# A change to a kernel

A Trainium2 kernel in Tile. Each change is traced through the code before it is run; then its result is given, and at the end why.

## The inputs

From the reference program:

~~~python
D_MODEL = 1024
BATCH = 1
SEQ = 1024
DEPTH = 1
HEAD_DIM = 64
N_HEADS_DIL = 8
N_HEADS_FOX = 8
D_DIL = N_HEADS_DIL * HEAD_DIM
D_FOX = N_HEADS_FOX * HEAD_DIM
D_MIX = D_DIL + D_FOX
D_IN = 3 * D_DIL + 3 * D_FOX + N_HEADS_FOX
DILATED_BRANCHES = ((128, 1), (512, 4), (2048, 16))
SEG = 128
BLOCK_Q = 128
N_BUCKETS = 32
MAX_DISTANCE = 2048
N_GROUPS = 4
EXPERTS_PER_GROUP = 8
N_EXPERTS = N_GROUPS * EXPERTS_PER_GROUP
TOP_K_IN_GROUP = 2
D_EXPERT = 256
EPS = 1e-6
SCALE = HEAD_DIM ** -0.5
NEG_INF = -1e30
kernel_name = "hymba_dilated_fox_hmoe_layer"
_drawn_inputs = setup_inputs
def setup_inputs(seed: int = 0) -> dict:
    key = jax.random.key(seed)
    ks = jax.random.split(key, 20)
    f32 = jnp.float32
    nrm = lambda k, shape, s: jax.random.normal(k, shape, f32) * s
    return {
        "x": nrm(ks[0], (BATCH, SEQ, D_MODEL), 1.0),
        "w_in": nrm(ks[1], (DEPTH, D_MODEL, D_IN), D_MODEL ** -0.5),
        "b_forget": 2.0 + nrm(ks[2], (DEPTH, N_HEADS_FOX), 0.5),
        "attn_norm": 1.0 + nrm(ks[3], (DEPTH, D_MODEL), 0.02),
        "out_norm_dil": 1.0 + nrm(ks[4], (DEPTH, D_DIL), 0.02),
        "out_norm_fox": 1.0 + nrm(ks[5], (DEPTH, D_FOX), 0.02),
        "w_out": nrm(ks[6], (DEPTH, D_MIX, D_MODEL), D_MIX ** -0.5),
        "ffn_norm": 1.0 + nrm(ks[7], (DEPTH, D_MODEL), 0.02),
        "w_router_group": nrm(ks[8], (DEPTH, D_MODEL, N_GROUPS), D_MODEL ** -0.5),
        "b_router_group": nrm(ks[9], (DEPTH, N_GROUPS), 0.01),
        "w_router_expert": nrm(ks[10], (DEPTH, D_MODEL, N_EXPERTS), D_MODEL ** -0.5),
        "b_router_expert": nrm(ks[11], (DEPTH, N_EXPERTS), 0.01),
        "w_expert_gate": nrm(ks[12], (DEPTH, N_EXPERTS, D_MODEL, D_EXPERT), D_MODEL ** -0.5),
        "w_expert_up": nrm(ks[13], (DEPTH, N_EXPERTS, D_MODEL, D_EXPERT), D_MODEL ** -0.5),
        "w_expert_down": nrm(ks[14], (DEPTH, N_EXPERTS, D_EXPERT, D_MODEL), D_EXPERT ** -0.5),
        "rel_bias": nrm(ks[15], (N_BUCKETS, N_HEADS_DIL), 0.5),
        "final_norm": 1.0 + nrm(ks[16], (D_MODEL,), 0.02),
    }
def setup_inputs(seed=0):
    import zlib
    import numpy as np
    out = dict(_drawn_inputs(seed))
    spreads = {}
    factors = {'out_norm_dil': 3.134,
     'out_norm_fox': 3.173,
     'ffn_norm': 2.757,
     'b_router_group': 6.914,
     'b_router_expert': 4.002,
     'final_norm': 2.867}
    for name, (base, spread) in spreads.items():
        noise = np.random.default_rng([zlib.crc32(name.encode()), seed]).standard_normal(out[name].shape)
        drawn = base * np.exp(spread * noise) if base else spread * noise
        out[name] = __import__('jax').numpy.asarray(drawn.astype(out[name].dtype))
    for name, factor in factors.items():
        out[name] = (out[name] * factor).astype(out[name].dtype)
    return out
~~~

## The kernel

This version passes the check below. Parts that the changes do not touch are left out, as marked.

~~~python
import math
from contextlib import ExitStack
import numpy as np
import concourse.bass as bass
import concourse.tile as tile
from concourse import mybir
from concourse._compat import with_exitstack
from concourse.masks import make_identity
F32 = mybir.dt.float32
F32R = mybir.dt.float32r
BF = mybir.dt.bfloat16
I32 = mybir.dt.int32
AF = mybir.ActivationFunctionType
ALU = mybir.AluOpType
AX = mybir.AxisListType
PSUM = bass.MemoryType.PSUM
DRAM = bass.MemoryType.DRAM
P = 128
T = 1024
D = 1024
NT = T // P
KT = D // P
NE = 32
FE = 256
EPS = 1e-6
NEG = -1e30
BIG = 3e38
RW = 1152
RC = 288
NR = 8
FIX1 = 1
GA = 0
KS = 1
GQ = lambda nc: nc.gpsimd
NW = 0
DV = 0
HS, HQ = 1, 1
EC, PL = 1, ()
LH = 0
S1 = 1
AHD = ("r2 r3", "r4 r5", "s0 r6 r7", "r8 d6", "d0 d1", "d2 d3", "r9", "d4 d5")
LATE = ("r10",)
FIX2 = 1
XF = (0, 0, 1, 1, 0, 0, 1, 2)
FSE, FSO = 25, 25
BT = 8
ORD = ((0, 1, 2, 3), (1, 2, 3, 0))
F7 = 41
NK = 3
SP = 1
# ... lines 51 to 53 left out
AHEAD = 4
ND = 7
EV = 0
OOB = 4 * T
@with_exitstack
def hymba_layer(ctx, tc, x, w_in, b_forget, attn_norm, out_norm_dil, out_norm_fox, w_out, ffn_norm,
# ... lines 60 to 64 left out
    dram = ctx.enter_context(tc.tile_pool(name="dram", bufs=1, space=DRAM))
    const = ctx.enter_context(tc.tile_pool(name="const", bufs=1))
    bigp = ctx.enter_context(tc.tile_pool(name="bigp", bufs=4))
    ps = ctx.enter_context(tc.tile_pool(name="ps", bufs=1, space=PSUM))
    def bank(tag, bufs):
        return ps.tile([P, 512], F32, tag=tag, name=tag, bufs=bufs)
    b_s = lambda: bank("s", 3)
    b_pt = lambda: bank("pt", 2)
    b_pv = lambda: bank("pv", 1)
    b_pj = lambda: bank("pj", 2)
    R_d = dram.tile([8, RW], F32, name="R_d")
    G_d = dram.tile([8, P, RW], F32, name="G_d")
    C_d = dram.tile([8, T], F32, name="C_d")
    O_d = dram.tile([T, D], F32, name="O_d")
    XD_d = dram.tile([T, D], F32, name="XD_d")
    X2_d = dram.tile([T, D + 4], F32, name="X2_d")
    Y_d = dram.tile([2 * T, D], F32, name="Y_d")
    def bc_rows(src, n):
        return bass.AP(tensor=src.tensor, offset=src.offset, ap=[[0, P], [1, n]])
    def split(hi, lo, src, eng=None):
        ins = nc.scalar.activation(hi, src, AF.Copy)
        (eng or nc.vector).tensor_tensor(lo, src, hi, op=ALU.subtract)
        return ins
    warm = const.tile([P, 1], F32, name="warm")
    nc.vector.memset(warm, 1.0)
    nc.scalar.activation(warm, warm, AF.Sqrt)
    ident = const.tile([P, P], F32, name="ident")
    make_identity(nc, ident)
    identb = const.tile([P, P], BF, name="identb")
    nc.vector.tensor_copy(identb, ident)
    maskb = const.tile([P, P], BF, name="maskb")
    tri = const.tile([P, P], F32, name="tri")
    ones = const.tile([P, P], F32, name="ones")
    onesb = const.tile([P, P], BF, name="onesb")
    stri = const.tile([P, P], BF, name="stri")
    jp = const.tile([P, P], F32, name="jp")
# ... lines 101 to 103 left out
    nc.vector.tensor_scalar(stri, jp, 0.0, None, op0=ALU.is_gt)
    nc.vector.memset(ones, 1.0)
    nc.vector.memset(onesb, 1.0)
    zeros = const.tile([P, P], F32, name="zeros")
    nc.vector.memset(zeros, 0.0)
    ssg = const.tile([P, 2, 4, NT], F32, name="ssg")
    rso = const.tile([P, 2, NT], F32, name="rso")
    hT = [bigp.tile([P, 4, T], F32R, tag="big", name=f"hT{i}") for i in range(4)]
    hTh = lambda kt: hT[kt // 4][:, kt % 4, :]
    hTl = lambda kt: hT[2 + kt // 4][:, kt % 4, :]
    wp = ctx.enter_context(tc.tile_pool(name="wst", bufs=1))
    raw_d, want = {}, []
    queued = []
    def hold(d, ins):
        tc.add_manual_dep(d.ins, ins.name,
                          mybir.DependencyInfo(mybir.DependencyClass.Sync, mybir.DependencyReason.DATA),
                          reason="bounded DMA backlog")
    def wload(dst, src, behind=None):
        d = nc.sync.dma_start(dst, src)
        queued.append(d.ins)
        if len(queued) > AHEAD:
            hold(d, queued[-1 - AHEAD])
        if behind is not None:
            hold(d, behind)
    NRING = 9
    def expert(i):
        q, c = divmod(i, 4)
        return 2 * q + (0, 16, 17, 1)[c]
    half = lambda tag: wp.tile([P, 2, 4, FE], F32, tag=tag, name="ring", bufs=2)
    ring = []
    def load_r(n, behind=None):
        if n >= 2 * NE:
            return
        i, h = divmod(n, 2)
        e = expert(i)
        for i, w in enumerate((w_gate, w_up)):
            wload(ring[n % NRING][:, i], w[e][h * 512:(h + 1) * 512, :].rearrange("(k p) f -> p k f", p=P), behind)
    with ExitStack() as actx:
        ap = actx.enter_context(tc.tile_pool(name="attn", bufs=1))
        gain = wp.tile([P, D], F32, tag="q2", name="gain", bufs=2)
        xpair = []
        def load_x(t):
            if t % 2 == 0:
                xpair.append(wp.tile([P, 2, D], F32, tag="q1", name="xt", bufs=2))
            xt = xpair[-1][:, t % 2]
            nc.sync.dma_start(xt, x[t * P:(t + 1) * P, :])
            return xt
        def norm_in(t, xt):
            sq = ap.tile([P, D], F32, tag="on", name="sq", bufs=1)
            ss = ap.tile([P, 1], F32, tag="nm", name="ss", bufs=8)
            nc.scalar.activation(sq, xt, AF.Square, accum_out=ss)
            rs = ap.tile([P, 1], F32, tag="nm", name="rs", bufs=8)
# ... lines 156 to 158 left out
            h = ap.tile([P, D], F32, tag="prob", name="h", bufs=4)
# ... lines 160 to 167 left out
        def bias_table():
            rb = ap.tile([P, P], F32, tag="pth", name="rb", bufs=3)
# ... lines 170 to 172 left out
            at = ap.tile([4, P], F32, tag="pth", name="at", bufs=3)
            nc.gpsimd.iota(at, pattern=[[1, P]], base=0, channel_multiplier=-32, allow_small_or_imprecise_dtypes=True)
            rn = ap.tile([4, P], F32, tag="pth", name="rn", bufs=3)
            nc.vector.tensor_scalar(rn, at, 0.0, NEG, op0=ALU.is_ge, op1=ALU.mult)
            nc.vector.scalar_tensor_tensor(rn, at, 8.0, rn, op0=ALU.is_lt, op1=ALU.mult)
            oh = ap.tile([P, 3, RC], F32, tag="prob", name="oh", bufs=4)
            nc.sync.dma_start(oh, onehot[0:P])
            on = ap.tile([4, 3, RC], F32, tag="prob", name="on", bufs=4)
            nc.sync.dma_start(on, onehot[P:P + 4])
            L = wp.tile([P, 3, RC], F32, tag="q1", name="L", bufs=2)
            M = ap.tile([P, RC], F32, tag="on", name="M", bufs=1)
# ... lines 184 to 198 left out
        def load_w(c0, cn, kts=KT, k0=0, spare=False, eng=None, extra=0):
            raw = wp.tile([P, kts, cn + extra], F32, tag="wraw", name="wraw", bufs=2)
# ... lines 201 to 205 left out
            if spare:
                hi = ap.tile([P, kts, cn], F32R, tag="bias", name="whi", bufs=2)
                lo = ap.tile([P, kts, cn], F32R, tag="bias", name="wlo", bufs=2)
            else:
                hl = wp.tile([P, 2, kts, cn], F32R, tag="whl", name="whl", bufs=2)
# ... lines 211 to 213 left out
        lf = ap.tile([P, 8, NT], F32, name="lf")
        bfb = ap.tile([P, 8], F32, name="bfb")
        nc.sync.dma_start(bfb, bc_rows(b_forget, 8))
        def forget_sum():
            tmp = ap.tile([P, 8, NT], F32, name="ftmp")
# ... lines 219 to 225 left out
            lfa = ap.tile([P, 8, NT], F32, name="lfa")
# ... lines 227 to 232 left out
            nct = ap.tile([64, P], F32, tag="prob", name="nct", bufs=4)
            nc.vector.tensor_scalar(nct, bk[:64, :P], -1.0, None, op0=ALU.mult)
            nc.sync.dma_start(C_d.rearrange("h (t j) -> (h t) j", j=P), nct)
        def load_v(quad):
            c0 = (1024 if quad < 2 else 2560) + (quad % 2) * 256
            return [load_w(c0, 256, 4, k0, extra=0 if quad else 8) for k0 in (0, 4)]
# ... lines 239 to 253 left out
        def new_v():
            return ap.tile([P, NT, 4, P], F32R, tag="vq", name="vq")
        def q_cols(pair):
            fox, j = divmod(pair, 4)
            return fox * 1536 + j * P
        def proj_qk(pair, wq=None):
            qb = q_cols(pair)
            both = [wp.tile([P, 2, T], F32R, tag=n, name=n, bufs=2) for n in ("q1", "q2", "k2")]
# ... lines 262 to 285 left out
        def load_bias(pair, hd):
            fox, j = divmod(pair, 4)
            h = 2 * j + hd
            bias = ap.tile([P, T], F32, tag="bias", name="bias", bufs=2)
            if fox:
                nc.sync.dma_start(bias, bass.AP(tensor=C_d.tensor, offset=C_d.offset + h * T, ap=[[0, P], [1, T]]))
            else:
                nc.sync.dma_start(G_d[h], bass.AP(tensor=R_d.tensor, offset=R_d.offset + h * RW, ap=[[0, P], [1, RW]]))
                nc.sync.dma_start(bias, bass.AP(tensor=G_d.tensor, offset=G_d.offset + h * P * RW + 127,
                                                ap=[[RW - 1, P], [1, T]]))
            return bias
        def scores(pr, fox, qk, bias, den, hd, st):
            q1, q2, k2 = qk
            for qq in range(2):
# ... lines 300 to 302 left out
                pt_ = ap.tile([P, T], F32, tag="prob", name="prob", bufs=4)
                nm = None
                for c0, n in ([(0, 384), (384, 256)] if qi == 4 else [(c, min(512, nk - c)) for c in range(0, nk, 512)]):
# ... lines 306 to 313 left out
                    nm2 = ap.tile([P, 1], F32, tag="nm", name="nm", bufs=8)
# ... lines 315 to 324 left out
        def values(pr, vq, vh, oT, hd, st):
            def trans_q(jj, qq, tp):
                diag = jj == st
                for kk in range(2):
                    kb = 2 * jj + kk
                    if diag and kk == 1:
                        if qq == 0:
                            continue
                        o = 256
                    else:
                        o = kk * 256 + qq * P
                    nc.tensor.transpose(tp[:, o:o + P], pr[qq][:, kb * P:(kb + 1) * P], ident)
            def trans(jj, tp=None):
                diag = jj == st
                if tp is None:
                    tp = b_pt()
                    trans_q(jj, 0, tp)
                trans_q(jj, 1, tp)
                n = 384 if diag else 512
                pth = ap.tile([P, 512], F32R, tag="pth", name="pth", bufs=3)
                ptl = ap.tile([P, 512], F32R, tag="ptl", name="ptl", bufs=3)
                split(pth[:, :n], ptl[:, :n], tp[:, :n])
                return pth, ptl
# ... lines 348 to 371 left out
            ol = ap.tile([64, 256], F32, tag="ol", name="ol", bufs=2)
            nc.scalar.activation(ol, pv[64:128, :256], AF.Copy)
            nc.vector.tensor_tensor(oT[hd * 64:hd * 64 + 64, st * 256:(st + 1) * 256], pv[0:64, :256], ol, op=ALU.add)
        def finish_pair(pair, oT, den):
            rden = ap.tile([P, NT, 2], F32, tag="rden", name="rden", bufs=2)
            nc.vector.reciprocal(rden, den)
            on = ap.tile([P, NT, 2, 64], F32, tag="on", name="on", bufs=1)
# ... lines 379 to 389 left out
            for t in range(NT):
                sc = ap.tile([P, P], F32, tag="sc", name="sc", bufs=2)
# ... lines 392 to 400 left out
        def load_wo(half):
            for k in range(4):
                raw = wp.tile([P, D], F32, tag="wraw", name="woraw", bufs=2)
                r0 = (half * 4 + k) * P
                nc.sync.dma_start(raw, w_out[r0:r0 + P, :])
                hi, lo, g = wo[2 * half][:, k, :], wo[2 * half + 1][:, k, :], gO[:, half, k:k + 1]
                nc.scalar.activation(hi, raw, AF.Copy, scale=g)
                nc.vector.scalar_tensor_tensor(lo, raw, g, hi.bitcast(F32), op0=ALU.mult, op1=ALU.subtract)
        def out_dil():
            load_wo(0)
            nxt = None
            xts_ = [wp.tile([P, 2, D], F32, tag=tag, name="xtd", bufs=2) for tag in ("q2", "k2")]
            ohl = wp.tile([P, 2, 2, 512], F32R, tag="q1", name="odhl", bufs=2)
            for t in range(NT + 1):
                cur = nxt
                if t < NT:
                    rows = slice(t * P, (t + 1) * P)
                    ot = wp.tile([P, 512], F32, tag="wraw", name="otd", bufs=2)
# ... lines 419 to 461 left out
        for i, _ in enumerate(g0):
# ... lines 463 to 465 left out
        gT = const.tile([P, KT], F32, name="gT")
        nc.sync.dma_start(gT, ffn_norm.rearrange("o (k p) -> p (o k)", p=P))
        gO = const.tile([P, 2, 4], F32, name="gO")
# ... lines 469 to 471 left out
        first, last = ORD[0][0], ORD[1][3]
# ... lines 473 to 475 left out
        def run_fill(upto):
            nonlocal fdone
            while fill is not None and fdone < upto:
                fdone += 1
                next(fill, None)
        def values_of(u, pr):
            p, hd, st = u
            if st == first and hd == 0:
                oTs[p] = ap.tile([P, T], F32, tag="oT", name="oT", bufs=1)
            yield from values(pr, vqs[p // 2], (p % 2) * 2 + hd, oTs[p], hd, st)
            if st == last and hd == 1:
                finish_pair(p, oTs[p], dens[p])
        nfill, fsteps, steps = 0, 1, 0
        pend = None
        for u in units + [None]:
            sc = iter(())
            if u is not None:
                p, hd, st = u
                if hd == 0 and st == first:
                    run_fill(999)
                    dens[p] = ap.tile([P, NT, 2], F32, tag="den", name="den", bufs=2)
# ... lines 497 to 521 left out
            if u is not None and hd == 0 and st == first:
# ... lines 523 to 531 left out
                else:
                    wo = [bigp.tile([P, 4, D], F32R, tag="big", name=f"wo{i}") for i in range(4)]
                    fill, nfill, fsteps = out_dil(), 24, F7
        run_fill(999)
    mw = ctx.enter_context(tc.tile_pool(name="mw", bufs=1))
    rdp = ctx.enter_context(tc.tile_pool(name="rdp", bufs=1))
    def row(name, i):
        pool, tag = ((mw, "row"), (wp, "wraw"))[i % 2]
        return pool.tile([P, D + 4], F32, tag=tag, name=name, bufs=2)
    big_pair = lambda name: bigp.tile([P, 2, 2, 4, FE], F32, tag="big", name=name)
    big_gw = lambda name: bigp.tile([P, 2, 2, 2, 512], F32R, tag="big", name=name)
    pairA = big_pair("rpairA")
    gws = [big_gw("gw0")]
    rdx_ = bigp.tile([P, 2, 2, D], F32, tag="big", name="rdx")
# ... lines 546 to 551 left out
    def load_d(e, behind=None):
        if e % ND < 4:
            rd = rdp.tile([P, 2, D], F32, tag="rd", name="rd", bufs=4)
        else:
            rd = rdx[e % ND - 4]
        wload(rd, w_down[expert(e)].rearrange("(k p) f -> p k f", p=P), behind)
        raw_d[e] = rd
    def split_quarter(raw, m, eng=None):
        w, q = gws[m // 2 % 2][:, m % 2], m % 2
        src = raw[:, :, 2 * q:2 * q + 2, :].rearrange("p i k f -> p k i f")
        hi, lo = (w[:, i].rearrange("p k (i f) -> p k i f", f=FE) for i in range(2))
        split(hi, lo, src, eng)
    def split_half(n, eng=None, load=True):
        if n < 2 * NE:
            for q in range(2):
                split_quarter(ring[n % NRING], 2 * n + q, (nc.gpsimd, None)[q] if eng == 'mix' else eng)
            if n and load:
                want.append(n + NRING)
                while len(want) > (LAG if n >= LAG0 else 0):
                    load_r(want.pop(0))
    def gather(xg, src_ix):
        return nc.gpsimd.indirect_dma_start(out=xg, out_offset=None, in_=X2_d[:, :],
                                     in_offset=bass.IndirectOffsetOnAxis(ap=src_ix, axis=0),
                                     bounds_check=T - 1, oob_is_err=False)
    def trans_x(xg):
        tps = []
        for g in range(2):
            tp = b_pt()
            for j in range(4):
                kt = 4 * g + j
                nc.tensor.transpose(tp[:, j * P:(j + 1) * P], xg[:, kt * P:(kt + 1) * P], ident)
            tps.append(tp)
        return tps
    def evac_x(tp, j, g):
        side = j % 3 == 1
        xt = [x_[g][:, :, 0::3] if side else x_[g][:, :, 1:3] for x_ in (xh, xl)]
        src = lambda k: tp[:, k * P:(k + 1) * P].rearrange("p (b c) -> p b c", b=2)
        for k in range(4):
            nc.scalar.activation(xt[0][:, k], src(k), AF.Copy, scale=gT[:, 4 * g + k:4 * g + k + 1])
        for k in range(4):
            nc.vector.scalar_tensor_tensor(xt[1][:, k], src(k), gT[:, 4 * g + k:4 * g + k + 1], xt[0][:, k].bitcast(F32),
                                           op0=ALU.mult, op1=ALU.subtract)
    def after(*ins):
        st = ExitStack()
        for i in ins:
            st.enter_context(tc.issue_after(i))
        return st
    dstM = const.tile([P, 3, 8], I32, name="dstM")
    srcM = const.tile([P, 3, 8], I32, name="srcM")
    srcF = const.tile([P, 3, 2], I32, name="srcF")
    eqA = const.tile([P, 2, 8], F32, name="eqA")
    L = mw.tile([P, NT, 40], F32, name="Lg")
    mx = mw.tile([P, NT, 2, 8], F32, name="mx")
    with tc.tile_pool(name="p4", bufs=1) as p4:
        rraw = rdp.tile([P, KT, 40], F32, tag="rd", name="rraw", bufs=4)
        nc.sync.dma_start(rraw[:, :, 0:4], w_rg.rearrange("(k p) c -> p k c", p=P))
        nc.vector.memset(rraw[:, :, 4:8], 0.0)
        nc.sync.dma_start(rraw[:, :, 8:40], w_re.rearrange("(k p) c -> p k c", p=P))
        nc.vector.tensor_tensor(rraw, rraw, gT[:, :, None].to_broadcast([P, KT, 40]), op=ALU.mult)
        wr = p4.tile([P, KT, 80], F32R, name="wr")
        nc.vector.tensor_copy(wr[:, :, 0:40], rraw)
        nc.vector.tensor_tensor(wr[:, :, 40:80], rraw, wr[:, :, 0:40], op=ALU.subtract)
        fold = tri[0:80, 0:40]
        nc.vector.tensor_scalar(fold, jp[0:80, 0:40], -40.0, None, op0=ALU.is_equal)
        nc.vector.scalar_tensor_tensor(fold, jp[0:80, 0:40], 0.0, fold, op0=ALU.is_equal, op1=ALU.add)
        br = p4.tile([P, 40], F32, name="br")
        nc.vector.memset(br[:, 4:8], -BIG)
        nc.sync.dma_start(br[:, 0:4], bc_rows(b_rg, 4))
        nc.sync.dma_start(br[:, 8:40], bc_rows(b_re, 32))
        io = const.tile([P, P], F32, name="io")
        nc.gpsimd.iota(io, pattern=[[1, P]], base=0, channel_multiplier=0, allow_small_or_imprecise_dtypes=True)
        dst1 = p4.tile([P, NT, 2], F32, name="dst1")
        nc.gpsimd.iota(dst1, pattern=[[2 * P, NT], [1, 2]], base=-OOB, channel_multiplier=2,
                       allow_small_or_imprecise_dtypes=True)
        table = b_pv()
        acc = const.tile([P, NT + 1, NE], BF, name="acc")
        nc.vector.memset(acc[:, 0, :], 0.0)
        sgn = p4.tile([P, NE], F32, name="sgn")
        nc.vector.memset(sgn, 1.0)
        for down_ in (slice(1, 16, 2), slice(16, 32, 2)):
            nc.vector.memset(acc[0:1, 0, down_], 1.0 - P)
            nc.vector.memset(sgn[:, down_], -1.0)
        tm = p4.tile([P, 2, 8], F32, name="tm")
        nc.vector.memset(tm, 0.0)
        E_k = const.tile([P, NT, 2], F32, name="E_k")
        POS = const.tile([P, NT, 2], F32, name="POS")
        VALS = const.tile([P, NT, 2, 2], F32R, name="VALS")
        rs2 = p4.tile([P, NT], F32, name="rs2")
        rms2 = p4.tile([P, NT], F32, name="rms2")
        def load_o(g):
            ot = rdp.tile([P, 4, 512], F32, tag="rd", name="ot", bufs=4)
            nc.sync.dma_start(ot, O_d[g * 512:(g + 1) * 512, 512:].rearrange("(t p) c -> p t c", p=P))
            return [ot[:, t] for t in range(4)]
        def norm_o(t, ot):
            nc.scalar.activation(ot, ot, AF.Copy, scale=rso[:, 1, t:t + 1])
            oh_ = p4.tile([P, 512], F32R, tag="oTh", name="oTh", bufs=2)
            ol_ = p4.tile([P, 512], F32R, tag="oTl", name="oTl", bufs=2)
            tp = b_pt()
            for j in range(4):
                nc.tensor.transpose(tp[:, j * P:(j + 1) * P], ot[:, j * P:(j + 1) * P], ident)
            split(oh_, ol_, tp)
            return oh_, ol_
        def load_xd(t):
            xt = row("x4", t)
            nc.sync.dma_start(xt[:, 0:D], XD_d[t * P:(t + 1) * P, :])
            return xt
        hi_done = {}
        def out_proj(t, o, x2):
            rows = slice(t * P, (t + 1) * P)
            oh_, ol_ = o
            ss = p4.tile([P, 2], F32, tag="ss", name="ss", bufs=2)
# ... lines 663 to 686 left out
        def router(t, x2):
            hs = []
            for g in range(2):
# ... lines 690 to 693 left out
                hx = p4.tile([P, 4, 2, P], F32R, tag="h2", name="h2", bufs=2)
# ... lines 695 to 703 left out
            ls = p4.tile([80, 256], F32, tag="ls", name="ls", bufs=1)
# ... lines 705 to 710 left out
        U32 = mybir.dt.uint32
        V = nc.vector
        V.tensor_copy(VALS, dst1[:, :, :, None].to_broadcast([P, NT, 2, 2]))
        meta = p4.tile([P, NT, 4], F32, name="meta")
        V.memset(meta, 0.0)
        def gates():
            Q = GQ(nc)
            tl = lambda shape, name: p4.tile([P] + shape, F32, name=name)
            eg, e2, ce, ome = tl([NT, 4], "eg"), tl([NT], "e2"), tl([NT], "ce"), tl([NT], "ome")
            gs = eg[:, :, 2]
            nc.gpsimd.tensor_tensor(eg, L[:, :, 0:4], mx[:, :, 0, 0:1].to_broadcast([P, NT, 4]), op=ALU.subtract)
            nc.scalar.activation(eg, eg, AF.Exp)
            Q.tensor_tensor(e2, mx[:, :, 1, 1], mx[:, :, 1, 0], op=ALU.subtract)
            e2_done = nc.scalar.activation(e2, e2, AF.Exp)
            nc.gpsimd.tensor_tensor(eg[:, :, 0:2], eg[:, :, 0:2], eg[:, :, 2:4], op=ALU.add)
            nc.gpsimd.tensor_tensor(gs, eg[:, :, 0], eg[:, :, 1], op=ALU.add)
            nc.gpsimd.tensor_tensor(gs, gs, rms2, op=ALU.mult)
            nc.gpsimd.tensor_copy(meta[:, :, 0], rs2)
            V.scalar_tensor_tensor(ce, e2, 1.0, gs, op0=ALU.add, op1=ALU.mult)
            if DV:
                Q.tensor_scalar(ome, e2, -1.0, 1.0, op0=ALU.mult, op1=ALU.add)
                V.tensor_tensor(meta[:, :, 1], e2, ce, op=ALU.divide)
                V.tensor_tensor(meta[:, :, 2], ome, ce, op=ALU.divide)
            else:
                V.reciprocal(ce, ce)
                Q.tensor_tensor(meta[:, :, 1], ce, e2, op=ALU.mult)
                Q.tensor_tensor(meta[:, :, 2], ce, meta[:, :, 1], op=ALU.subtract)
            nc.sync.dma_start(X2_d[:, D:D + 4].rearrange("(t p) c -> p t c", p=P), meta)
            return e2_done.ins
        def route(t):
            tl = lambda shape, name, dt=F32: p4.tile([P] + shape, dt, tag=name, name=name, bufs=1 if name in ("pm", "Os", "sel4") else 2)
            gl, Le = L[:, t, 0:8], L[:, t, 8:40]
            ix = tl([2, 8], "ix", U32)
            V.max(mx[:, t, 0, :], gl)
            V.max_index(ix[:, 0, :], mx[:, t, 0, :], gl)
            ixf = tl([3], "ixf")
            V.tensor_copy(ixf[:, 0:1], ix[:, 0, 0:1])
            goh = tl([4], "goh")
            V.tensor_scalar(goh, io[:, 0:4], ixf[:, 0:1], None, op0=ALU.is_equal)
            sel4 = tl([4, 8], "sel4")
            V.tensor_tensor(sel4, Le.rearrange("p (g j) -> p g j", j=8), goh[:, :, None].to_broadcast([P, 4, 8]),
                            op=ALU.mult)
            sel = tl([8], "sel")
            V.tensor_reduce(sel, sel4.rearrange("p g j -> p j g"), axis=AX.X, op=ALU.add)
            V.max(mx[:, t, 1, :], sel)
            V.max_index(ix[:, 1, :], mx[:, t, 1, :], sel)
            V.tensor_copy(ixf[:, 1:3], ix[:, 1, 0:2])
            ek = E_k[:, t, :]
            V.scalar_tensor_tensor(ek, ixf[:, 0:1].to_broadcast([P, 2]), 8.0, ixf[:, 1:3], op0=ALU.mult, op1=ALU.add)
            O = tl([2, NE], "Ohot")
            V.tensor_tensor(O, io[:, None, 0:NE].to_broadcast([P, 2, NE]),
                            ek[:, :, None].to_broadcast([P, 2, NE]), op=ALU.is_equal)
            Ab = tl([NE], "Ab", BF)
            V.tensor_tensor(Ab, O[:, 0, :], O[:, 1, :], op=ALU.add)
            yield None
            pb = b_pj()
            nc.tensor.matmul(pb[:, 0:NE], onesb, acc[:, t, :], start=True, stop=False)
            nc.tensor.matmul(pb[:, 0:NE], stri, Ab, start=False, stop=True)
            V.tensor_tensor(acc[:, t + 1, :], acc[:, t, :], Ab, op=ALU.add)
            rhs = tl([2, NE], "rhs", F32R)
            V.tensor_tensor(rhs, O, dst1[:, t, :, None].to_broadcast([P, 2, NE]), op=ALU.mult)
            Os = tl([2, NE], "Os")
            V.tensor_tensor(Os, O, sgn[:, None, :].to_broadcast([P, 2, NE]), op=ALU.mult)
            pm = tl([2, NE], "pm")
            V.tensor_tensor(pm, pb[:, None, 0:NE].to_broadcast([P, 2, NE]), Os, op=ALU.mult)
            V.tensor_reduce(POS[:, t, :], pm, axis=AX.X, op=ALU.add)
            yield None
            for k in range(2):
                po = p4.tile([P, P], F32R, tag=f"po{k}", name=f"po{k}", bufs=1)
                V.tensor_scalar(po, io, POS[:, t, k:k + 1], None, op0=ALU.is_equal)
                last = nc.tensor.matmul(table[:, 0:NE], po, rhs[:, k], start=(t + k == 0),
                                 stop=(t == NT - 1 and k == 1), skip_group_check=True)
            yield last
        ots = load_o(0)
        xds = {t: load_xd(t) for t in range(2)}
        o_t = {t: norm_o(t, ots[t]) for t in range(2)}
        ots += load_o(1)
        x2s, ro = {}, {}
        gr, none = iter(()), iter(())
        step = lambda g: next(g, None)
        R, ro = {}, {}
        with tc.manual_schedule(engines={mybir.EngineType.PE}):
            for t in range(NT):
                x2s[t] = xds.pop(t)
                gp = out_proj(t, o_t.pop(t), x2s[t])
                R[t] = router(t, x2s[t])
                step(gp)
                if t > 1:
                    step(R[t - 2])
                    ro[t - 2] = route(t - 2)
                    step(ro[t - 2])
                step(gp)
                if t:
                    step(R[t - 1])
                    step(R[t - 1])
                step(gp)
                step(ro.get(t - 3, none))
                step(gp)
                if t:
                    step(R[t - 1])
                step(ro.get(t - 2, none))
                if t + 2 < NT:
                    xds[t + 2] = load_xd(t + 2)
                    o_t[t + 2] = norm_o(t + 2, ots[t + 2])
                if t < NT - 1:
                    step(gp)
                for op in AHD[t].split():
                    (load_r if op[0] == "r" else load_d if op[0] == "d" else split_half)(int(op[1:]))
            step(R[NT - 1])
            step(R[NT - 1])
            step(gp)
            step(R[NT - 2])
            ro[NT - 2] = route(NT - 2)
            step(ro[NT - 2])
            step(ro[NT - 3])
            step(R[NT - 1])
            step(R[NT - 1])
            step(ro[NT - 2])
            step(ro[NT - 2])
            ro = route(NT - 1)
            step(ro)
            step(ro)
            tab_done = step(ro)
        e2_done = gates()
        with after(tab_done.ins):
            for _ in range(NW):
                nc.tensor.matmul(b_pj()[:, 0:NT * 40], ident, L.rearrange("p t e -> p (t e)"), start=True, stop=True)
        tab = table[:, 0:NE].rearrange("p (b q o) -> p b o q", b=2, o=2)
        LO, HI, ALL = slice(0, 64), slice(64, P), slice(0, P)
        V.tensor_scalar(eqA, tab[:, 0], 0.0, None, op0=ALU.is_equal)
        V.tensor_tensor(tm[HI, 0], eqA[HI, 0], tab[LO, 1, 0], op=ALU.mult)
        V.tensor_tensor(tm[LO, 1], eqA[LO, 1], tab[HI, 1, 1], op=ALU.mult)
        V.scalar_tensor_tensor(dstM[:, 0:2], tm, float(OOB), tab[:, 0], op0=ALU.add, op1=ALU.add)
        for h in range(2):
            rows = (HI, LO)[h]
            V.tensor_scalar(dstM[rows, 2], tab[rows, 1, h], float(OOB), None, op0=ALU.add)
        V.tensor_scalar(srcM, dstM, 1, None, op0=ALU.logical_shift_right)
        idx_ready = V.tensor_scalar(srcF, srcM[:, :, 0:2], T - 1, None, op0=ALU.min)
        if S1:
            with after(idx_ready.ins, e2_done):
                split_half(1, None, False)
    def load_y():
        yys = []
        for i in range(NT // 2):
            yy = bigp.tile([P, 2, 2, D], F32, tag="big", name="fy")
            for k in range(2):
                t = 2 * i + k
                nc.sync.dma_start(yy[:, k], Y_d[2 * t * P:2 * (t + 1) * P, :].rearrange("(p k) c -> p k c", k=2))
                yys.append(yy[:, k])
        return yys
    early = {}
    def combine_kept(t, bks, ks):
        for n, bk in enumerate(bks):
            for i in ks:
                for q in range(2):
                    nc.tensor.matmul(bk, hots[i // 2][:, i % 2, t], kept[i][:, q, n * 512:(n + 1) * 512],
                                     start=(i + q == 0), stop=(i == NK - 1 and q == 1))
    def final(combine):
        yys = load_y()
        for yy in yys:
            nc.gpsimd.tensor_tensor(yy[:, 0, :], yy[:, 0, :], yy[:, 1, :], op=ALU.add)
        def finish_out(t):
            o, ss = yys[t][:, 0, :], sss[t]
            nc.vector.reciprocal(ss, ss)
            halves = [slice(0, D)] if t < NT - 1 else [slice(0, 512), slice(512, D)]
            for c in halves:
                (nc.gpsimd if t in PL and combine else nc.vector).scalar_tensor_tensor(
                    o[:, c], o[:, c], ss, gain_l[:, c], op0=ALU.mult, op1=ALU.mult)
                nc.sync.dma_start(out[t * P:(t + 1) * P, c], o[:, c])
        sss = []
        for t, yy in enumerate(yys):
# ... lines 882 to 893 left out
            ss = mo.tile([P, 1], F32, tag="fss", name="fss", bufs=3)
            if t < NT - 1:
                nc.scalar.activation(yy[:, 1, :], o, AF.Square, accum_out=ss)
            else:
                s2 = [mo.tile([P, 1], F32, tag="gate", name="fs2", bufs=2) for _ in range(2)]
# ... lines 899 to 905 left out
    mo = ctx.enter_context(tc.tile_pool(name="mo", bufs=1))
    xh, xl = ([mo.tile([P, 4, 4, 64], F32R, name=f"{n}{g}") for g in range(2)] for n in ("xh", "xl"))
    def gate_up(gu, c0, h):
        for k in range(4):
            kt = 4 * h + k
            wh, wl = (gws[h][:, k // 2, i, k % 2] for i in range(2))
            ah, al = (a[h][:, k].rearrange("p b c -> p (b c)")[:, c0:c0 + P] for a in (xh, xl))
            nc.tensor.matmul(gu, ah, wh, start=(kt == 0), stop=False)
            nc.tensor.matmul(gu, ah, wl, start=False, stop=False)
            nc.tensor.matmul(gu, al, wh, start=False, stop=(kt == KT - 1))
    def gate_cols(parts):
        gs = mo.tile([P, 2], F32, tag="gate", name="gate", bufs=2)
        for to, xg, rows, first, mask in parts:
            g = gs[to]
            nc.scalar.activation(g[:, 0:1], xg[rows, D:D + 1], AF.Copy, scale=1.0 if mask is None else mask[rows])
            nc.vector.tensor_scalar(g[:, 1:2], xg[rows, D + 2:D + 3], first[rows], xg[rows, D + 1:D + 2],
                                    op0=ALU.mult, op1=ALU.add)
        return gs
    def act_mul(gu, gs):
        sg = mo.tile([P, FE], F32, tag="sg", name="sg", bufs=1)
        nc.scalar.activation(sg, gu[:, 0:256], AF.Silu, scale=gs[:, 0:1])
        nc.vector.scalar_tensor_tensor(sg, sg, gs[:, 1:2], gu[:, 256:512], op0=ALU.mult, op1=ALU.mult)
        return sg
    def trans_h(hm):
        tp = b_pv()
        for j in range(2):
            nc.tensor.transpose(tp[:, j * P:(j + 1) * P], hm[:, j * P:(j + 1) * P], ident)
        ht = mo.tile([P, 256], F32, tag="ht", name="ht", bufs=1)
        nc.scalar.activation(ht, tp[:, :256], AF.Copy)
        return ht
# ... lines 936 to 949 left out
    def scatter(y, dst_ix):
        return nc.gpsimd.indirect_dma_start(out=Y_d[:, :], out_offset=bass.IndirectOffsetOnAxis(ap=dst_ix, axis=0),
                                     in_=y, in_offset=None, bounds_check=2 * T - 1, oob_is_err=False)
    def overflow_list():
# ... lines 954 to 958 left out
        lim = mo.tile([NE, 7], F32, name="lim")
        nc.gpsimd.iota(lim, pattern=[[P, 7]], base=P, channel_multiplier=0, allow_small_or_imprecise_dtypes=True)
        more = mo.tile([NE, 7], F32, name="more")
        nc.vector.tensor_tensor(more, cb[:NE, 0:7], lim, op=ALU.is_gt)
        ov = mo.tile([NE, 1], F32, name="ov")
        nc.vector.tensor_reduce(ov, more, axis=AX.X, op=ALU.add)
        desc = mo.tile([NE, 1], F32, name="desc")
        nc.vector.tensor_scalar(desc, cb[:NE, NO:NO + 1], 0.0, None, op0=ALU.is_gt)
        cm = mo.tile([NE, NO], BF, name="cm")
# ... lines 968 to 970 left out
        shb = mo.tile([NE, NE], BF, name="shb")
# ... lines 972 to 976 left out
        conf = mo.tile([NE, 1], F32, name="conf")
        nc.vector.tensor_scalar(conf, pc[:NE, 0:1], 1.5 * P, None, op0=ALU.is_gt)
        nc.vector.tensor_tensor(ov, ov, conf, op=ALU.add)
        ovb = mo.tile([NE, NO], BF, name="ovb")
        nc.vector.tensor_copy(ovb, ov.to_broadcast([NE, NO]))
        yield None
        sb_ = b_pj()
        nc.tensor.matmul(sb_[:NE, 0:NO], stri[:NE, :NE], ovb, start=True, stop=True)
        yield None
        stt = mo.tile([NE, 1], F32, name="stt")
        nc.vector.tensor_copy(stt, sb_[:NE, 0:1])
        en = mo.tile([NE, 1], F32, name="en")
        nc.vector.tensor_tensor(en, stt, ov, op=ALU.add)
        i1 = zeros[:NE, 0:NO]
        nc.vector.tensor_scalar(i1, io[:NE, 0:NO], stt, None, op0=ALU.is_ge)
        ind = mo.tile([NE, NO], BF, name="ind")
        nc.vector.scalar_tensor_tensor(ind, io[:NE, 0:NO], en, i1, op0=ALU.is_lt, op1=ALU.mult)
        vals = mo.tile([NE, 4, P], BF, tag="ht", name="vals", bufs=1)
        nc.gpsimd.iota(vals[:, 0, :], pattern=[[0, P]], base=0, channel_multiplier=1, allow_small_or_imprecise_dtypes=True)
        nc.vector.tensor_copy(vals[:, 1, :], stt.to_broadcast([NE, P]))
        nc.vector.tensor_copy(vals[:, 2, :], conf.to_broadcast([NE, P]))
        nc.vector.tensor_copy(vals[:, 3, :], desc.to_broadcast([NE, P]))
        yield None
        lb_ = b_pj()
        rows = [vals[:, 0, :], vals[:, 1, :], onesb[:NE], vals[:, 2, :], vals[:, 3, :]]
        for i, v in enumerate(rows):
            nc.tensor.matmul(lb_[:, i * NO:(i + 1) * NO], v, ind, start=True, stop=True)
        yield None
        lst = ones[:, 0:5 * NO].rearrange("p (i r) -> p i r", r=NO)
        nc.vector.tensor_copy(lst, lb_[:, 0:5 * NO].rearrange("p (i r) -> p i r", r=NO))
        nov = mo.tile([P, 1], F32, name="nov")
        nc.vector.tensor_reduce(nov, lst[:, 2, :], axis=AX.X, op=ALU.add)
        novi = mo.tile([P, 1], I32, name="novi")
        nc.vector.tensor_copy(novi, nov)
        rr = mo.tile([P, 1], F32, name="rr")
        nc.vector.memset(rr, 0.0)
        over.extend((lst, novi, rr))
    RI = (0, 2, 1)
    gsrc = lambda j: (srcF if j < 5 else srcM)[:, RI[j % 3], j // 3:j // 3 + 1]
    hts = {}
    xgs = [row(f"xg{i}", i) for i in range(4)] + [mo.tile([P, D + 4], F32, name="xg4")]
    NX = len(xgs)
    gd = [gather(xgs[j], gsrc(j)) for j in range(NX)]
    for i, op in enumerate(LATE):
        (load_r if op[0] == "r" else load_d)(int(op[1:]), gd[GA].ins if i >= LH else None)
    for g, tp in enumerate(trans_x(xgs[0])):
        evac_x(tp, 0, g)
    par = mo.tile([P, 3, 8], I32, name="par")
    nc.vector.tensor_scalar(par, dstM, 1, None, op0=ALU.bitwise_and)
    firstM = mo.tile([P, 3, 8], F32, name="firstM")
    nc.vector.tensor_scalar(firstM, par, 0, None, op0=ALU.is_equal)
    mkA = mo.tile([P, 2, 8], F32, name="mkA")
    nc.vector.tensor_scalar(mkA, eqA, -1.0, 1.0, op0=ALU.mult, op1=ALU.add)
    fA1 = mo.tile([P, 8], F32, name="fA1")
    nc.vector.tensor_copy(fA1, firstM[:, 1])
    nc.vector.memset(fA1[0:64], 1.0)
    epsT = mo.tile([P, 1], F32, name="epsT")
    nc.vector.memset(epsT, EPS)
    tok0 = mo.tile([P, NT], F32, name="tok0")
    nc.gpsimd.iota(tok0, pattern=[[P, NT]], base=0, channel_multiplier=0, allow_small_or_imprecise_dtypes=True)
    srcL = mo.tile([P, NK], F32, name="srcL")
    rel = mo.tile([P, NK, NT], F32, name="rel")
    kept, hots, over = [], [], []
    NO = 24
    nob = mo.tile([P, NO], BF, name="nob")
    nc.vector.memset(nob, -1.0)
    hms = {}
    ET = mybir.EngineType
    with tc.manual_schedule(engines={ET.PE, ET.Pool, ET.Activation, ET.DVE}):
        def job(i):
            q, c = divmod(i, 4)
            x0, xq, x1 = (xgs[(3 * q + k) % NX] for k in range(3))
            f0, f1, fq = (firstM[:, k, q:q + 1] for k in range(3))
            m0, m1 = (mkA[:, k, q:q + 1] for k in range(2))
            e0, e1 = (eqA[:, k, q:q + 1] for k in range(2))
            return ((((ALL, x0, ALL, f0, m0),), ((ALL, x0, ALL, f0),), 64),
                    (((LO, x0, HI, f0, e0), (HI, xq, HI, fq, None)), ((LO, x0, HI, None), (HI, xq, HI, fq)), 128),
                    (((LO, xq, LO, fq, None), (HI, x1, LO, f1, e1)), ((LO, xq, LO, fq), (HI, x1, LO, f1)), 0),
                    (((ALL, x1, ALL, f1, m1),), ((ALL, x1, ALL, fA1[:, q:q + 1]),), 64))[c]
        def finish(i, ht):
# ... lines 1057 to 1061 left out
            if c:
# ... lines 1063 to 1067 left out
                else:
                    if i == NE - 2:
                        hts[0] = trans_h(hms.pop(NE - 1))
                    yk = wp.tile([P, 2, D], F32R, tag=("q1", "k2", "q1")[c - 1], name="yk", bufs=2)
# ... lines 1072 to 1077 left out
        def token_onehot(i):
            if i % 2 == 0:
                hots.append(wp.tile([P, 2, NT, P], F32R, tag=("k2", "q2")[i // 2], name="oh", bufs=2))
            nc.vector.tensor_tensor(hots[i // 2][:, i % 2], io[:, None, :].to_broadcast([P, NT, P]),
                                    rel[:, i, :, None].to_broadcast([P, NT, P]), op=ALU.is_equal)
# ... lines 1083 to 1128 left out
        gain_l = rdp.tile([P, D], F32, tag="rd", name="gain_l", bufs=4)
# ... lines 1130 to 1134 left out
    with tc.For_i(0, n_over, 1):
# ... lines 1136 to 1143 left out
        es = mo.tile([P, 5], F32, name="es")
        nc.vector.tensor_reduce(es, s16, axis=AX.X, op=ALU.add)
        off = mo.tile([P, 1], F32, name="off")
        nc.vector.tensor_tensor(off, rr, es[:, 1:2], op=ALU.subtract)
        nc.vector.tensor_tensor(off, off, es[:, 3:4], op=ALU.subtract)
        nc.vector.tensor_scalar(off, off, float(P), float(P), op0=ALU.mult, op1=ALU.add)
        ei = mo.tile([P, 1], I32, name="ei")
# ... lines 1151 to 1160 left out
        ovd = rdp.tile([P, 2, D], F32, tag="rd", name="ovd", bufs=4)
        nc.sync.dma_start(ovd, w_down[bass.ds(e_reg, 1)].rearrange("o (k p) f -> p (o k) f", p=P))
        pq = tri[:, 32:48].rearrange("p (t k) -> p t k", k=2)
        pc = mo.tile([P, 2], F32, name="pc")
# ... lines 1165 to 1172 left out
        for g in range(2):
            po = rdp.tile([P, 8, P], F32R, tag="rd", name="po2", bufs=4)
# ... lines 1175 to 1180 left out
        t2 = mo.tile([P, 1], F32, name="t2")
        nc.vector.tensor_copy(t2, tb2[:, 0:1])
        d2 = mo.tile([P, 1], I32, name="d2")
        nc.vector.tensor_scalar(d2, t2, float(OOB), None, op0=ALU.add)
        c2 = mo.tile([P, 1], I32, name="c2")
        c2b = mo.tile([P, 1], I32, name="c2b")
        nc.vector.tensor_scalar(c2, d2, 1, None, op0=ALU.logical_shift_right)
        f2 = mo.tile([P, 1], F32, name="f2")
# ... lines 1189 to 1215 left out
_INS = ["x", "w_in", "b_forget", "attn_norm", "out_norm_dil", "out_norm_fox", "w_out", "ffn_norm",
        "w_router_group", "b_router_group", "w_router_expert", "b_router_expert",
        "w_expert_gate", "w_expert_up", "w_expert_down", "rel_bias", "final_norm"]
def kernel(**inputs):
# ... lines 1220 to 1223 left out
    for name in _INS:
        a = np.ascontiguousarray(inputs[name])
        arrays[f"in_{name}"] = a
        args.append(nc.dram_tensor(f"in_{name}", a.shape, mybir.dt.from_np(a.dtype), kind="ExternalInput").ap())
    oh = _bias_onehot()
    arrays["bias_onehot"] = oh
    args.append(nc.dram_tensor("bias_onehot", oh.shape, F32, kind="ExternalInput").ap())
    args.append(nc.dram_tensor("out_0", (1, T, D), F32, kind="ExternalOutput").ap())
# ... lines 1232 to 1236 left out
~~~

## The check

Each version is built for the chip and then run in the instruction-level simulator with its race detector on. The run must end, and the outputs must be finite and agree with the reference within bounds. A version can fail by a data race, a semaphore race, a deadlock, NaN or inf, wrong values, a read of memory that it has not written, or a refusal by the build. The simulator fills memory that was never written with NaN and refuses most reads of bytes that still belong to an earlier tile. Tile gives a tile its slot at its first write; tiles of one tag take their slots in the order in which the code first writes them, while other ready work may be reordered; a deadlock over slots is found when the kernel is built.

## Change 1, to the kernel above

~~~diff
--- before.py
+++ after.py
@@ -32,7 +32,7 @@
 GA = 0
 KS = 1
 GQ = lambda nc: nc.gpsimd
-NW = 0
+KEEP = 48
 DV = 0
 HS, HQ = 1, 1
 EC, PL = 1, ()
@@ -599,6 +599,7 @@
     dstM = const.tile([P, 3, 8], I32, name="dstM")
     srcM = const.tile([P, 3, 8], I32, name="srcM")
     srcF = const.tile([P, 3, 2], I32, name="srcF")
+    srcF0 = const.tile([P, 2], I32, name="srcF0")
     eqA = const.tile([P, 2, 8], F32, name="eqA")
     L = mw.tile([P, NT, 40], F32, name="Lg")
     mx = mw.tile([P, NT, 2, 8], F32, name="mx")
@@ -781,6 +782,65 @@
                 last = nc.tensor.matmul(table[:, 0:NE], po, rhs[:, k], start=(t + k == 0),
                                  stop=(t == NT - 1 and k == 1), skip_group_check=True)
             yield last
+        def route_last():
+            a, n = NT - 2, 2
+            tl = lambda shape, name, dt=F32: p4.tile([P, n] + shape, dt, name=name)
+            ix = tl([2, 8], "ixl", U32)
+            for i in range(n):
+                V.max(mx[:, a + i, 0, :], L[:, a + i, 0:8])
+                V.max_index(ix[:, i, 0, :], mx[:, a + i, 0, :], L[:, a + i, 0:8])
+                if i == 0:
+                    yield None
+            ixf = tl([3], "ixfl")
+            V.tensor_copy(ixf[:, :, 0], ix[:, :, 0, 0])
+            goh = tl([4], "gohl")
+            V.tensor_tensor(goh, io[:, None, 0:4].to_broadcast([P, n, 4]), ixf[:, :, 0:1].to_broadcast([P, n, 4]),
+                            op=ALU.is_equal)
+            sel4 = tl([4, 8], "sel4l")
+            V.tensor_tensor(sel4, L[:, a:a + n, 8:40].rearrange("p t (g j) -> p t g j", j=8),
+                            goh[:, :, :, None].to_broadcast([P, n, 4, 8]), op=ALU.mult)
+            sel = tl([8], "sell")
+            V.tensor_reduce(sel, sel4.rearrange("p t g j -> p t j g"), axis=AX.X, op=ALU.add)
+            for i in range(n):
+                V.max(mx[:, a + i, 1, :], sel[:, i])
+                V.max_index(ix[:, i, 1, :], mx[:, a + i, 1, :], sel[:, i])
+            V.tensor_copy(ixf[:, :, 1:3], ix[:, :, 1, 0:2])
+            ek = E_k[:, a:a + n, :]
+            V.scalar_tensor_tensor(ek, ixf[:, :, 0:1].to_broadcast([P, n, 2]), 8.0, ixf[:, :, 1:3], op0=ALU.mult, op1=ALU.add)
+            O = tl([2, NE], "Ohotl")
+            V.tensor_tensor(O, io[:, None, None, 0:NE].to_broadcast([P, n, 2, NE]),
+                            ek[:, :, :, None].to_broadcast([P, n, 2, NE]), op=ALU.is_equal)
+            Ab = tl([NE], "Abl", BF)
+            V.tensor_tensor(Ab, O[:, :, 0, :], O[:, :, 1, :], op=ALU.add)
+            yield None
+            pb = b_pj()
+            nc.tensor.matmul(pb[:, 0:NE], onesb, acc[:, a, :], start=True, stop=False)
+            nc.tensor.matmul(pb[:, 0:NE], stri, Ab[:, 0], start=False, stop=True)
+            nc.tensor.matmul(pb[:, NE:2 * NE], onesb, acc[:, a, :], start=True, stop=False)
+            nc.tensor.matmul(pb[:, NE:2 * NE], onesb, Ab[:, 0], start=False, stop=False)
+            nc.tensor.matmul(pb[:, NE:2 * NE], stri, Ab[:, 1], start=False, stop=True)
+            Os = tl([2, NE], "Osl")
+            V.tensor_tensor(Os, O, sgn[:, None, None, :].to_broadcast([P, n, 2, NE]), op=ALU.mult)
+            rhs = tl([2, NE], "rhsl", F32R)
+            V.tensor_tensor(rhs, O, dst1[:, a:a + n, :, None].to_broadcast([P, n, 2, NE]), op=ALU.mult)
+            pm = tl([2, NE], "pml")
+            V.tensor_tensor(pm, pb[:, 0:2 * NE].rearrange("p (t e) -> p t e", e=NE)[:, :, None, :].to_broadcast([P, n, 2, NE]),
+                            Os, op=ALU.mult)
+            V.tensor_reduce(POS[:, a:a + n, :], pm, axis=AX.X, op=ALU.add)
+            yield None
+            for i in range(n):
+                for k in range(2):
+                    po = p4.tile([P, P], F32R, tag=f"po{k}", name=f"po{k}", bufs=1)
+                    V.tensor_scalar(po, io, POS[:, a + i, k:k + 1], None, op0=ALU.is_equal)
+                    last = nc.tensor.matmul(table[:, 0:NE], po, rhs[:, i, k], start=False,
+                                            stop=(i == n - 1 and k == 1), skip_group_check=True)
+            for i in range(n):
+                V.tensor_tensor(acc[:, a + i + 1, :], acc[:, a + i, :], Ab[:, i], op=ALU.add)
+            yield last
+        def keep(n):
+            for _ in range(n):
+                nc.tensor.matmul(idle[:, 0:NT * NE], onesb, acc[:, 0:NT, :].rearrange("p t e -> p (t e)"),
+                                 start=True, stop=True)
         ots = load_o(0)
         xds = {t: load_xd(t) for t in range(2)}
         o_t = {t: norm_o(t, ots[t]) for t in range(2)}
@@ -820,25 +880,27 @@
             step(R[NT - 1])
             step(gp)
             step(R[NT - 2])
-            ro[NT - 2] = route(NT - 2)
-            step(ro[NT - 2])
+            rl = route_last()
+            step(rl)
             step(ro[NT - 3])
+            idle = b_s()
             step(R[NT - 1])
+            keep(3)
             step(R[NT - 1])
-            step(ro[NT - 2])
-            step(ro[NT - 2])
-            ro = route(NT - 1)
-            step(ro)
-            step(ro)
-            tab_done = step(ro)
+            keep(12)
+            step(rl)
+            step(rl)
+            keep(5)
+            step(rl)
+            keep(KEEP)
         e2_done = gates()
-        with after(tab_done.ins):
-            for _ in range(NW):
-                nc.tensor.matmul(b_pj()[:, 0:NT * 40], ident, L.rearrange("p t e -> p (t e)"), start=True, stop=True)
         tab = table[:, 0:NE].rearrange("p (b q o) -> p b o q", b=2, o=2)
         LO, HI, ALL = slice(0, 64), slice(64, P), slice(0, P)
         V.tensor_scalar(eqA, tab[:, 0], 0.0, None, op0=ALU.is_equal)
         V.tensor_tensor(tm[HI, 0], eqA[HI, 0], tab[LO, 1, 0], op=ALU.mult)
+        off0 = p4.tile([P, 2], I32, name="off0")
+        V.tensor_tensor(off0, tm[:, 0, 0:2], tab[:, 0, 0, 0:2], op=ALU.add)
+        V.tensor_scalar(srcF0, off0, 2 * T - 1, 1, op0=ALU.bitwise_and, op1=ALU.logical_shift_right)
         V.tensor_tensor(tm[LO, 1], eqA[LO, 1], tab[HI, 1, 1], op=ALU.mult)
         V.scalar_tensor_tensor(dstM[:, 0:2], tm, float(OOB), tab[:, 0], op0=ALU.add, op1=ALU.add)
         for h in range(2):
@@ -1012,7 +1074,10 @@
         nc.vector.memset(rr, 0.0)
         over.extend((lst, novi, rr))
     RI = (0, 2, 1)
-    gsrc = lambda j: (srcF if j < 5 else srcM)[:, RI[j % 3], j // 3:j // 3 + 1]
+    def gsrc(j):
+        if j < 5 and j % 3 == 0:
+            return srcF0[:, j // 3:j // 3 + 1]
+        return (srcF if j < 5 else srcM)[:, RI[j % 3], j // 3:j // 3 + 1]
     hts = {}
     xgs = [row(f"xg{i}", i) for i in range(4)] + [mo.tile([P, D + 4], F32, name="xg4")]
     NX = len(xgs)
~~~

### Trace

1. The diff, in order.
   - `NW = 0` becomes `KEEP = 48`.
   - `srcF0` [P,2] I32 joins pool `const`.
   - `route_last()` batches tokens tiles 6 and 7, with new p4 tiles `ixl`, `ixfl`, `gohl`, `sel4l`, `sell`, `Ohotl`, `Abl`, `Osl`, `rhsl`, `pml`. It uses a `pj` bank, the `table` bank and tags `po0`/`po1`.
   - `keep(n)` issues matmuls into `idle`, reading `onesb` and `acc[:, 0:NT, :]`.
   - The tail replaces `route(6)` and `route(7)` by four steps of `rl`, takes `idle = b_s()`, and calls `keep(3)`, `keep(12)`, `keep(5)`, `keep(KEEP)`. `tab_done` and the NW loop go.
   - `off0` and `srcF0` are computed from `tm` and `tab`.
   - `gsrc` returns `srcF0` for j = 0 and 3.

2. Names removed. `NW` was used only in the removed printed loop, which ran zero times. `tab_done` was used only there. No printed line misses either.

3. Generator steps. `route_last` yields after the first `V.max`/`V.max_index` pair, after `Ab`, after `POS`, and at `last`: four yields. The tail calls `step(rl)` once, then twice, then once: four. Step one reads `L[:, 6]`; `step(R[NT - 2])` precedes it at the same place where `route(6)` used to start. `L[:, 7]` is read in step two, after both last `step(R[NT - 1])` calls, which is where `route(7)` used to start. The reads of L are covered.

4. Arithmetic of the ranks. For tile 6, `onesb*acc[6] + stri*Ab0` equals the old expression. For tile 7, `onesb*acc[6] + onesb*Ab0 + stri*Ab1` equals `onesb*acc[7] + stri*Ab1`, since acc[7] = acc[6] + Ab0. Is `acc[6]` there? `route(5)` takes its first step at t = 7, and `step(ro.get(t - 2, none))` at t = 7 is its second, which contains `V.tensor_tensor(acc[:, t + 1, :], ...)` with t = 5, so acc[6] is written. The operands agree with the old values.

5. Two groups in one `pj` bank. Group one covers columns 0:32 and ends before group two starts at 32:64 with start=True. The Trainium skill's PSUM page says the start flag clears bits over the whole bank but leaves data. Group one needs no further accumulation, so its sums remain. DVE reads columns 0:64 only, all written.

6. The `table` group. `start=False` on all four new matmuls: t = 0, k = 0 opened the bank, and `step(ro[NT - 3])` emits tile 5's pair before rl's last step. Columns 0:32 of 128 partitions are summed as before. `po0` and `po1` have bufs 1; each matmul frees its tile before the next write, and both orders are i-major, k-minor. No cycle arises.

7. Shapes and operands. `pm` multiplies a PSUM view [P,2,2,32] by an SBUF tile, so there is one PSUM input. `sel4l` is [P,2,4,8], and the reduce over "p t j g" gives [P,2,8], matching `sell`. `rhs[:, i, k]` is [P,32] F32R, `po` is F32R. All legal on DVE and PE.

8. Space. New p4 bytes per partition are 128+24+32+256+64+512+128+512+512+512+8 = 2688, plus 8 in const. The pool total cannot be formed from the printed lines, so no refusal can be derived.

9. `off0` and `srcF0`. Does masking give the same rows? A real entry is dst - 4096 with dst in 0..2047. In two's complement, AND 2047 gives dst, and shift by 1 gives the token, 0..1023. An empty entry is 0, giving token 0 where `srcF` gave min(2048, 1023) = 1023. Row 0 of X2_d is a real finite row. The gate of such a lane in job c = 0 is scaled by `m0` = 0, and its scatter index stays 4096, from `dstM`, beyond the bound. In the HI half, `tm[HI, 0]` is written on the line before `off0`; the LO half was zeroed by the memset. `tab[:, 0, 0, 0:2]` is b=0, o=0, q=0,1, which is what `dstM[:, 0, 0:2]` uses. Both ops of the tensor_scalar are bit ops on I32. The value is right.

10. `gsrc`. j = 0 gives column 0, j = 3 gives column 1; RI[0] = 0 matches the first plane. Unchanged meaning.

11. `idle` in tag `s`, 3 bufs. Its first write is in `keep(3)`, its last in `keep(48)`. Any `s` tile taken by the last `step(R[NT - 1])` is in left-out router lines; that step could use the other two slots. No deadlock can be derived.

12. `keep` operands. Output is 8*32 = 256 fp32 columns, inside one bank; both inputs are bf16. Who has written `acc[:, 0:8, :]` when `keep(3)` is reached? Indices by writer: 0 by the memset; 1 to 6 by `route(0)` to `route(5)`. Index 7 was written by `route(6)`, which no longer runs. Its only writer now is `V.tensor_tensor(acc[:, a + i + 1, :], ...)` with a = 6, i = 0, and that line stands in the fourth section of `route_last`, after the third yield.

13. Does another order rescue it? In program order, `keep(3)`, `keep(12)` and `keep(5)` all come before the fourth `step(rl)`. Tile tracks a read followed by a write as a dependency, so the DVE write of acc[7] waits for those 20 matmuls. They therefore read index 7 (columns 224:256 of the moving operand) before anything writes it, on every schedule. Of the `keep` calls, only `keep(48)` reads it after the write.

14. Are those bytes possibly initialised some other way? `acc` is a const tile of [P, 9, 32] BF, with one allocation, and its memsets touch only index 0. The other printed accesses are per-index. The bytes are thus the simulator's never-written fill. The matmul reads NaN, and its sums would land in `idle[:, 224:256]`, which nothing reads, so the final outputs would not carry it. The check nevertheless names a read of unwritten memory as a failure by itself.

15. Forecast. The batch routing, the bank sharing and the new index path hold. The certain fault is the first `keep(3)` matmul reading `acc[:, 7, :]`, 64 bytes per partition that nobody has written. It is met before any other candidate, and on every order. It should be reported as a read of unwritten memory; a NaN label on the idle sums is the nearest alternative, and a pass is possible only if a never-consumed read is ignored.

Verdict before the run: it reads memory that it has not written, or goes out of bounds (chance of passing: 8 in 100).

### Result

The version was refused by the build.

~~~text
ValueError: Not enough space for pool "p4" with 26.09375 kb per partition, max_allocated=0 in MemoryType.SB. There was 23.75 kb per partition left
  Pool allocated at kernel.py:606
  line 1298, in kernel: hymba_layer(tc, *args)
~~~

## Trying a fix

The build says that pool `p4` wants 26.09375 kb per partition and that 23.75 kb were left: 26720 against 24320 bytes, 2400 too many. Step 8 counted the new tiles but derived no refusal. With rows padded to 32 bytes, `route_last` and `off0` add 2720 bytes, and `srcF0` takes 32 from `const`. The four tiles `Ohotl`, `Osl`, `rhsl`, `pml` alone are 2048. A repair has to find 2400 bytes and keep the batching. Tags `oTh` and `oTl` hold two 2048-byte slots each, whose last users, the tiles of `norm_o(7)`, are read by `out_proj` steps that all precede `step(rl)`. The four tiles plus `sel4l` and `ixl` fit there. `srcF0` fits in the padding of `srcF`. The fault of steps 12 and 13 still stands behind this one: `keep` reads `acc` index 7 unwritten, so it has to stop at index 6.

~~~diff
--- before.py
+++ after.py
@@ -599,6 +599,6 @@
     dstM = const.tile([P, 3, 8], I32, name="dstM")
     srcM = const.tile([P, 3, 8], I32, name="srcM")
-    srcF = const.tile([P, 3, 2], I32, name="srcF")
-    srcF0 = const.tile([P, 2], I32, name="srcF0")
+    srcF = const.tile([P, 4, 2], I32, name="srcF")
+    srcF0 = srcF[:, 3]
     eqA = const.tile([P, 2, 8], F32, name="eqA")
     L = mw.tile([P, NT, 40], F32, name="Lg")
@@ -785,6 +785,6 @@
         def route_last():
             a, n = NT - 2, 2
-            tl = lambda shape, name, dt=F32: p4.tile([P, n] + shape, dt, name=name)
-            ix = tl([2, 8], "ixl", U32)
+            tl = lambda shape, name, dt=F32, **kw: p4.tile([P, n] + shape, dt, name=name, **kw)
+            ix = tl([2, 8], "ixl", U32, tag="oTl", bufs=2)
             for i in range(n):
                 V.max(mx[:, a + i, 0, :], L[:, a + i, 0:8])
@@ -797,5 +797,5 @@
             V.tensor_tensor(goh, io[:, None, 0:4].to_broadcast([P, n, 4]), ixf[:, :, 0:1].to_broadcast([P, n, 4]),
                             op=ALU.is_equal)
-            sel4 = tl([4, 8], "sel4l")
+            sel4 = tl([4, 8], "sel4l", tag="oTh", bufs=2)
             V.tensor_tensor(sel4, L[:, a:a + n, 8:40].rearrange("p t (g j) -> p t g j", j=8),
                             goh[:, :, :, None].to_broadcast([P, n, 4, 8]), op=ALU.mult)
@@ -808,5 +808,5 @@
             ek = E_k[:, a:a + n, :]
             V.scalar_tensor_tensor(ek, ixf[:, :, 0:1].to_broadcast([P, n, 2]), 8.0, ixf[:, :, 1:3], op0=ALU.mult, op1=ALU.add)
-            O = tl([2, NE], "Ohotl")
+            O = tl([2, NE], "Ohotl", tag="oTh", bufs=2)
             V.tensor_tensor(O, io[:, None, None, 0:NE].to_broadcast([P, n, 2, NE]),
                             ek[:, :, :, None].to_broadcast([P, n, 2, NE]), op=ALU.is_equal)
@@ -820,9 +820,9 @@
             nc.tensor.matmul(pb[:, NE:2 * NE], onesb, Ab[:, 0], start=False, stop=False)
             nc.tensor.matmul(pb[:, NE:2 * NE], stri, Ab[:, 1], start=False, stop=True)
-            Os = tl([2, NE], "Osl")
+            Os = tl([2, NE], "Osl", tag="oTh", bufs=2)
             V.tensor_tensor(Os, O, sgn[:, None, None, :].to_broadcast([P, n, 2, NE]), op=ALU.mult)
-            rhs = tl([2, NE], "rhsl", F32R)
+            rhs = tl([2, NE], "rhsl", F32R, tag="oTl", bufs=2)
             V.tensor_tensor(rhs, O, dst1[:, a:a + n, :, None].to_broadcast([P, n, 2, NE]), op=ALU.mult)
-            pm = tl([2, NE], "pml")
+            pm = tl([2, NE], "pml", tag="oTl", bufs=2)
             V.tensor_tensor(pm, pb[:, 0:2 * NE].rearrange("p (t e) -> p t e", e=NE)[:, :, None, :].to_broadcast([P, n, 2, NE]),
                             Os, op=ALU.mult)
@@ -840,5 +840,5 @@
         def keep(n):
             for _ in range(n):
-                nc.tensor.matmul(idle[:, 0:NT * NE], onesb, acc[:, 0:NT, :].rearrange("p t e -> p (t e)"),
+                nc.tensor.matmul(idle[:, 0:(NT - 1) * NE], onesb, acc[:, 0:NT - 1, :].rearrange("p t e -> p (t e)"),
                                  start=True, stop=True)
         ots = load_o(0)
@@ -908,5 +908,5 @@
             V.tensor_scalar(dstM[rows, 2], tab[rows, 1, h], float(OOB), None, op0=ALU.add)
         V.tensor_scalar(srcM, dstM, 1, None, op0=ALU.logical_shift_right)
-        idx_ready = V.tensor_scalar(srcF, srcM[:, :, 0:2], T - 1, None, op0=ALU.min)
+        idx_ready = V.tensor_scalar(srcF[:, 0:3], srcM[:, :, 0:2], T - 1, None, op0=ALU.min)
         if S1:
             with after(idx_ready.ins, e2_done):
~~~

The shared tags remove 2432 bytes, leaving 24288 against 24352 once `srcF0` no longer costs `const` anything. In `oTh` the order is `sel4l`, `Ohotl`, `Osl`; in `oTl` it is `ixl`, `rhsl`, `pml`. Each third tile waits only for a first one already consumed, so no cycle follows. `acc` indices 0 to 6 are written before `keep(3)`. Remaining risks are left-out uses of `srcF` as a whole tile, and a second fault in the batched routing. A pass is the likelier outcome. Chance of passing: 83 in 100.

The patched version passed the check.

The run confirms that the patched version builds and passes (it was not run on a chip). The patch cures the fault for the check and keeps the batching. `keep` gives up 32 columns per matmul, and the route tiles now wait for `oTh` and `oTl` slots. No run tested the `keep` hunk alone. "has to stop at index 6" is too strict: a lower index also reads written bytes. Merging `srcF0` was not needed, as 24288 is below 24320.

## Why change 1 failed

The deciding rule is that all slots of a pool must fit the bytes left in a partition, and the build's message applies it. In `route_last`, `tl` passes no tag, so each new name got a slot beside those of `route`, which still serves tiles 0 to 5. The printed p4 tiles came to 24000 bytes before the change, against 24352 left without `srcF0`. The margin was only 352 bytes.

On a chip. The build refuses this version, so no program exists and nothing reaches a chip.

The trace in hindsight. Step 8 went wrong: "The pool total cannot be formed from the printed lines". It can, since the p4 tiles are printed, down to `hx`, `ls`, `ss` and the two `po` tags. Its 2688 also left out the rounding of `ixfl` and `off0`, counted as 24 and 8 bytes where each takes 32, so it is 32 bytes too low. The 8 bytes it gives to `srcF0` in `const` are 32 as well.

The room can be bounded as well. The printed tiles of `const`, `bigp`, `wst`, `mw` and `rdp` take about 188000 bytes. The Trainium skill's SBUF page gives about 208 KiB usable, so at most about 24.4 KiB remains for p4.

Steps 12 to 15 forecast an unwritten read of `acc[:, 7, :]` by the first three `keep` calls. The printed lines support it, but no run showed it: the build stopped first, and the patched version reads only `acc[:, 0:NT - 1, :]`. Step 15's "It is met before any other candidate" is false.

Step 9 is too broad in giving token 0 to every empty entry: in the HI rows `tm` adds `tab[LO, 1, 0]`. The same sum goes into `dstM`, so "its scatter index stays 4096" is also false for the HI rows where that addend is not zero.

To carry over. When a change adds tiles under new names or tags to a pool that is open beside several large ones, add up that pool in bytes and bound the room from the other pools' printed tiles. Old tiles that another path still uses keep their slots.
